# A change to a kernel

A Trainium2 kernel in Tile. Each change is traced through the code before it is run; then its result is given, and at the end why.

## The inputs

From the reference program:

~~~python
D_MODEL = 2048
BATCH = 1
SEQ = 512
DEPTH = 1
GMLP_WIDTH = 1024
GMLP_GROUPS = 8
GMLP_GROUP_DIM = GMLP_WIDTH // GMLP_GROUPS
CHUNK = 128
ATTN_HEADS = 8
HEAD_DIM = 128
ATTN_WIDTH = ATTN_HEADS * HEAD_DIM
Q_LORA_RANK = 512
IDX_HEADS = 16
IDX_HEAD_DIM = 64
IDX_ROPE_DIM = 32
INDEX_TOPK = 256
QUERY_BLOCK = 128
ROPE_THETA = 10000.0
FFN_HIDDEN = -(-8 * D_MODEL // (3 * 256)) * 256
N_MOD = 6
NORM_EPS = 1e-6
COL_UV = 0
COL_QLAT = COL_UV + 2 * GMLP_WIDTH
COL_K = COL_QLAT + Q_LORA_RANK
COL_V = COL_K + ATTN_WIDTH
COL_KIDX = COL_V + ATTN_WIDTH
COL_IDXW = COL_KIDX + IDX_HEAD_DIM
COL_GATE = COL_IDXW + IDX_HEADS
IN_COLS = COL_GATE + 2 * D_MODEL
kernel_name = "hybrid_gmlp_dsa_gated_block"
_drawn_inputs = setup_inputs
def setup_inputs(seed: int = 0) -> dict:
    key = jax.random.key(seed)
    ks = iter(jax.random.split(key, 32))
    f32 = jnp.float32
    def nrm(shape, scale):
        return jax.random.normal(next(ks), shape, f32) * scale
    def gain(shape):
        return 1.0 + 0.1 * jax.random.normal(next(ks), shape, f32)
    L = DEPTH
    return {
        "x": nrm((BATCH, SEQ, D_MODEL), 1.0),
        "c": nrm((BATCH, D_MODEL), 1.0),
        "w_mod": nrm((L, D_MODEL, N_MOD * D_MODEL), 0.5 * D_MODEL ** -0.5),
        "b_mod": nrm((L, N_MOD * D_MODEL), 0.01),
        "g_pre_mix": gain((L, D_MODEL)),
        "g_post_mix": gain((L, D_MODEL)),
        "w_in": nrm((L, D_MODEL, IN_COLS), D_MODEL ** -0.5),
        "gmlp_ln_g": gain((L, GMLP_WIDTH)),
        "gmlp_ln_b": nrm((L, GMLP_WIDTH), 0.02),
        "gmlp_w_s": nrm((L, GMLP_GROUPS, CHUNK, CHUNK), CHUNK ** -0.5),
        "gmlp_b_s": gain((L, GMLP_GROUPS, CHUNK)),
        "q_lat_norm_g": gain((L, Q_LORA_RANK)),
        "w_q_up": nrm((L, Q_LORA_RANK, ATTN_WIDTH), Q_LORA_RANK ** -0.5),
        "w_qidx_up": nrm((L, Q_LORA_RANK, IDX_HEADS * IDX_HEAD_DIM), Q_LORA_RANK ** -0.5),
        "kidx_ln_g": gain((L, IDX_HEAD_DIM)),
        "kidx_ln_b": nrm((L, IDX_HEAD_DIM), 0.02),
        "w_proj_a": nrm((L, GMLP_WIDTH, D_MODEL), GMLP_WIDTH ** -0.5),
        "w_proj_b": nrm((L, ATTN_WIDTH, D_MODEL), ATTN_WIDTH ** -0.5),
        "w_out": nrm((L, D_MODEL, D_MODEL), D_MODEL ** -0.5),
        "g_pre_ffn": gain((L, D_MODEL)),
        "g_post_ffn": gain((L, D_MODEL)),
        "w_ffn_gate": nrm((L, D_MODEL, FFN_HIDDEN), D_MODEL ** -0.5),
        "w_ffn_up": nrm((L, D_MODEL, FFN_HIDDEN), D_MODEL ** -0.5),
        "w_ffn_down": nrm((L, FFN_HIDDEN, D_MODEL), FFN_HIDDEN ** -0.5),
    }
def setup_inputs(seed=0):
    import zlib
    import numpy as np
    out = dict(_drawn_inputs(seed))
    spreads = {}
    factors = {'b_mod': 3.15,
     'gmlp_ln_b': 21.95,
     'q_lat_norm_g': 2.831,
     'kidx_ln_g': 3.442,
     'kidx_ln_b': 8.0,
     'gmlp_ln_g': 2.705}
    for name, (base, spread) in spreads.items():
        noise = np.random.default_rng([zlib.crc32(name.encode()), seed]).standard_normal(out[name].shape)
        drawn = base * np.exp(spread * noise) if base else spread * noise
        out[name] = __import__('jax').numpy.asarray(drawn.astype(out[name].dtype))
    for name, factor in factors.items():
        out[name] = (out[name] * factor).astype(out[name].dtype)
    return out
~~~

## The kernel

This version passes the check below. Parts that the changes do not touch are left out, as marked.

~~~python
from contextlib import ExitStack
import numpy as np
import concourse.bass as bass
import concourse.tile as tile
from concourse import mybir
from concourse.masks import make_identity
F32 = mybir.dt.float32
F32R = mybir.dt.float32r
I32 = mybir.dt.int32
AF = mybir.ActivationFunctionType
ALU = mybir.AluOpType
AX = mybir.AxisListType
P = 128
S = 512
D = 2048
KD = D // P
FF = 5632
KF = FF // P
H = 8
HI = 16
HT = 256
EPS = 1e-6
FILL = -3.3e38
MARK = -3.4028e38
NEG = -1e30
DMA_AHEAD = 4
SPLIT_AHEAD = 2
FILL_UNITS = 5
KA = 5
PREP_RATE = 0.6
MODS_M = 20
LAST = 3
EV_SLACK = 0.0
PE_SLACK = 0.3
V_GPM, V_GOM, V_GPF, V_GOF, V_QG, V_LG, V_LB, N_VEC = 0, 16, 32, 48, 64, 68, 76, 84
class Side:
    def __init__(self, name, gen):
        self.name, self.gen, self.hold, self.ready, self.done = name, gen, 0, 0.0, False
        self.kind, self.arg = "ev", 0.0
        self.advance()
    def advance(self):
        try:
            self.kind, self.arg = next(self.gen)
        except StopIteration:
            self.done = True
class Step:
    def __init__(self, src, mm, n=1024, dur=5.2, post=None, pre=None, cost=0.0):
        self.src, self.mm, self.n, self.dur, self.post, self.pre, self.cost = src, mm, n, dur, post, pre, cost
def build(tc, a, out):
    nc = tc.nc
    with ExitStack() as ctx:
        ctx.enter_context(tc.manual_schedule())
        body(ctx, tc, nc, a, out)
def body(ctx, tc, nc, a, out):
    PSUM = bass.MemoryType.PSUM
    sy, gq = nc.sync, nc.gpsimd
    def tt(o, x, y, op):
        nc.vector.tensor_tensor(out=o, in0=x, in1=y, op=op)
    def ts(o, x, s1, op0, s2=None, op1=None):
        kw = {} if op1 is None else {"op1": op1}
        nc.vector.tensor_scalar(out=o, in0=x, scalar1=s1, scalar2=s2, op0=op0, **kw)
    def stt(o, x, s, y, op0, op1, **kw):
        nc.vector.scalar_tensor_tensor(out=o, in0=x, scalar=s, in1=y, op0=op0, op1=op1, **kw)
    def act(o, x, f, **kw):
        nc.scalar.activation(o, x, f, **kw)
    def f32(t):
        return t.bitcast(F32)
    def split(src, h, l):
        nc.scalar.copy(h, src)
        tt(l, src, f32(h), ALU.subtract)
    def pool(name, side="left", **kw):
        return tc.alloc_tile_pool(name=name, bufs=1, side=side, **kw)
    const = ctx.enter_context(tc.tile_pool(name="const", bufs=1))
    wp = ctx.enter_context(tc.tile_pool(name="wp", bufs=1))
    pp = ctx.enter_context(tc.tile_pool(name="pp", bufs=1, space=PSUM))
    drp = ctx.enter_context(tc.tile_pool(name="drp", bufs=1, space=bass.MemoryType.DRAM))
    def ps_mm(name="ps"):
        return pp.tile([P, 512], F32, name=name, tag="mm", bufs=4)
    def ps_aux(name="pa"):
        return pp.tile([P, 512], F32, name=name, tag="aux", bufs=4)
    def banks(name):
        return [ps_mm(name) if i < 4 else ps_aux(name) for i in range(8)]
    plan = []
# ... lines 84 to 86 left out
    def start(name, gen):
        side.append(Side(name, gen))
        side[-1].ready = max(now["ve"], now["pe"]) + 1.0
        side.sort(key=lambda s: s.name in ("mods", "index"))
# ... lines 91 to 106 left out
    def fetch(i):
        raw = wp.tile([P, 1024], F32, name="wraw", tag="wraw", bufs=3)
        sy.dma_start(raw[:, :plan[i].n], plan[i].src)
        loaded[i] = raw
    def load(i):
        pump()
        if not stream and i < len(plan) and i not in loaded:
            fetch(i)
    stream, used = [], {"row": 0}
    def pump():
        while stream:
            what, i = stream[0]
            if what == "w":
                if i >= 3 and i - 3 not in parts:
                    return
                fetch(i)
            else:
                if len(mods.raw) >= used["row"] + 3:
                    return
                mods.load(i)
            stream.pop(0)
    def divide(i):
        if i < len(plan) and i not in parts:
            while i not in loaded:
                load(i)
            st, raw = plan[i], loaded[i]
            h = wp.tile([P, 1024], F32R, name="wh", tag="wh", bufs=3)
            l = wp.tile([P, 1024], F32R, name="wl", tag="wl", bufs=3)
            split(raw[:, :st.n], h[:, :st.n], l[:, :st.n])
            parts[i] = (h, l)
    def ahead():
        return DMA_AHEAD if prepared["n"] == KD else DMA_AHEAD - 1
    def run():
        post, pcost = None, 0.0
        for i, st in enumerate(plan):
            if post:
                post()
# ... lines 144 to 173 left out
        if post:
            post()
    def mm3(ps, wh, wl, xh, xl, first, last):
        nc.tensor.matmul(ps, wl, xh, start=first, stop=False)
        nc.tensor.matmul(ps, wh, xh, start=False, stop=False)
        nc.tensor.matmul(ps, wh, xl, start=False, stop=last)
    def nat3(ps, xh, xl, wh, wl, first, last):
        nc.tensor.matmul(ps, xl, wh, start=first, stop=False)
        nc.tensor.matmul(ps, xh, wh, start=False, stop=False)
        nc.tensor.matmul(ps, xh, wl, start=False, stop=last)
    ident = const.tile([P, P], F32, name="ident")
    make_identity(nc, ident)
    ones = const.tile([P, P], F32, name="ones")
    nc.vector.memset(ones, 1.0)
    eps = const.tile([P, 1], F32, name="eps")
    nc.vector.memset(eps, EPS)
    vec = const.tile([P, N_VEC], F32, name="vec")
    bmod = const.tile([P, 96], F32, name="bmod")
    macc = const.tile([P, 2, 96], F32, name="macc")
    mod = const.tile([P, 96], F32, name="mod")
    gsm = const.tile([P, KD], F32, name="gsm")
    gsf = const.tile([P, KD], F32, name="gsf")
    gg = const.tile([P, 32], F32, name="gg")
    q_d = drp.tile([H, P, S], F32, name="q_d")
    k_d = drp.tile([H, P, S], F32, name="k_d")
    kn_d = drp.tile([8, P, 512], F32, name="kn_d")
    v_d = drp.tile([H, P, 4, P], F32, name="v_d")
    qi_d = drp.tile([3, 4, P, 512], F32R, name="qi_d")
    x1_d = drp.tile([4, P, D], F32, name="x1_d")
    gg_d = drp.tile([32, P], F32, name="gg_d")
    xpool = pool("xpool")
    Xh = xpool.tile([P, 2, KD, HT], F32R, name="Xh")
    Xl = xpool.tile([P, 2, KD, HT], F32R, name="Xl")
    def two(t):
        return t.rearrange("p (a t) -> p a t", a=2)
    def xm(t, k):
        return t[:, :, k, :]
    def xs(t, k, tok):
        return t[:, tok // 2, k, (tok % 2) * P:(tok % 2) * P + P]
    def rstd_cols(acc, nt):
        pc = ps_aux("pc")
        for t in range(nt):
            nc.tensor.matmul(pc[:, t:t + 1], acc[:, t * P:(t + 1) * P], ones[:, 0:1], start=True, stop=True)
        return pc
    def rstd_of(pc, nt, n, pl):
        r = pl.tile([P, 4], F32, name="rs", tag="rs", bufs=1)
        act(r[:, :nt], pc[:, :nt], AF.Sqrt, bias=eps[:, 0:1], scale=1.0 / n)
        nc.vector.reciprocal(out=r[:, :nt], in_=r[:, :nt])
        return r
    def row_of(r, nt):
        pb = ps_aux("pb")
        for t in range(nt):
            nc.tensor.matmul(pb[:, t * P:(t + 1) * P], r[:, t:t + 1].to_broadcast([P, P]), ident, start=True, stop=True)
        return pb
    def rstd_row(acc, nt, n, pl):
        return row_of(rstd_of(rstd_cols(acc, nt), nt, n, pl), nt)
    class Mods:
        def __init__(self, name, side_, queue, bufs):
            self.pool, self.queue, self.bufs = pool(name, side_), queue, bufs
            self.cb = self.pool.tile([P, D], F32, name="cb")
            self.raw = {}
        def load(self, i):
            self.raw[i] = []
            for hf in range(2):
                w = self.pool.tile([P, 1024], F32, name="modw", tag="modw", bufs=self.bufs)
                self.queue.dma_start(w, a["w_mod"][i, :, hf * 1024:(hf + 1) * 1024])
                self.raw[i].append(w)
        def half(self, i, hf):
            w = self.raw[i][hf]
            stt(w, w, 1.0, self.cb[:, hf * 1024:(hf + 1) * 1024], ALU.mult, ALU.mult, accum_out=macc[:, hf, i:i + 1])
        def end(self, i):
            stt(mod[:, i:i + 1], macc[:, 0, i:i + 1], macc[:, 1, i:i + 1], bmod[:, i:i + 1], ALU.add, ALU.add)
        def gen(self, rows, cost=2.0):
            rows = list(rows)
            if rows:
                self.load(rows[0])
            for n, i in enumerate(rows):
                for hf in range(2):
                    yield "ev", cost
                    self.half(i, hf)
                self.end(i)
                if n + 1 < len(rows):
                    self.load(rows[n + 1])
    gp = pool("gp", "right")
    vg = gp.tile([P, 4, 1024], F32, name="vg")
    u = gp.tile([P, 8, S], F32, name="u")
    mods = Mods("mp", "left", sy, 6)
    stp = pool("stp")
    xt = [stp.tile([P, 4, S], F32, name=f"xt{g}") for g in range(4)]
    rx = stp.tile([P, S], F32, name="rx")
    def xk(k):
        return xt[k // 4][:, k % 4, :]
    def row(i):
        mods.half(i, 0)
        mods.half(i, 1)
        mods.end(i)
        used["row"] += 1
        pump()
    def begin():
        crow = vg[0:1, 0:2, :].rearrange("p a n -> p (a n)")
        sy.dma_start(crow, a["c"].rearrange("(o n) -> o n", o=1))
        for g in range(4):
            sy.dma_start(xt[g], a["xt"][g])
            if g == 1:
                sy.dma_start(bmod, a["b_mod"])
                sy.dma_start(vec, a["vec"])
        stream.extend([("r", 16), ("r", 0), ("w", 0)])
        n, f, i = 1, 0.0, 1
        while n < KD:
            f += 1.0 if i < KA else PREP_RATE
            while f >= 1.0 and n < KD:
                stream.extend([("r", 16 + n), ("r", n)])
                n, f = n + 1, f - 1.0
            stream.append(("w", i))
            i += 1
        pump()
        pcs = []
        for i in range(4):
            pcs.append(ps_mm("pc"))
            nc.tensor.matmul(pcs[i], ones[0:1, :], crow[:, i * 512:(i + 1) * 512], start=True, stop=True)
        sums = [u[:, 4, :], u[:, 5, :]]
        for k in range(KD):
            if k in (6, 10):
                for i in range(2):
                    i += (k - 6) // 2
                    nc.scalar.copy(mods.cb[:, i * 512:(i + 1) * 512], pcs[i])
            sq = sums[k] if k < 2 else stp.tile([P, S], F32, name="sq", tag="sq", bufs=3)
            act(sq, xk(k), AF.Square)
            if k >= 2:
                tt(sums[k % 2], sums[k % 2], sq, ALU.add)
        tt(sums[0], sums[0], sums[1], ALU.add)
        pc = rstd_cols(sums[0], 4)
        row(16)
        r = rstd_of(pc, 4, D, stp)
        row(0)
        pb = row_of(r, 4)
        tt(xk(0), xk(0), pb, ALU.mult)
        nc.scalar.copy(rx, pb)
    def prep(k):
        if k:
            row(k)
        stt(gsm[:, k:k + 1], mod[:, 16 + k:17 + k], 1.0, vec[:, V_GPM + k:V_GPM + k + 1], ALU.add, ALU.mult)
        act(xk(k), xk(k), AF.Identity, bias=mod[:, k:k + 1], scale=gsm[:, k:k + 1])
        nc.scalar.copy(xm(Xh, k), two(xk(k)))
        if k and k + 1 < KD:
            mods.half(17 + k, 0)
        tt(xm(Xl, k), two(xk(k)), f32(xm(Xh, k)), ALU.subtract)
        if k == 0:
            divide(0)
            mods.half(17 + k, 0)
        if k + 1 < KD:
            mods.half(17 + k, 1)
            mods.end(17 + k)
            used["row"] += 1
            pump()
            tt(xk(k + 1), xk(k + 1), rx, ALU.mult)
    cur = {}
    def natural8(w, key, ks, first, last, post=None, pre=None):
        for k in ks:
            def mm(h, l, k=k):
                if k == first:
                    cur[key] = banks(key)
                for c in range(2):
                    for t in range(4):
                        nat3(cur[key][c * 4 + t], xs(Xh, k, t), xs(Xl, k, t), h[:, c * 512:(c + 1) * 512],
                             l[:, c * 512:(c + 1) * 512], k == first, k == last)
            plan.append(Step(a[w][k], mm, post=post if k == last else None,
                             pre=(lambda k=k: pre(k)) if pre else None))
    def feats8(w, key, ks, first, last, post=None, pre=None):
        for k in ks:
            def mm(h, l, k=k):
                if k == first:
                    cur[key] = banks(key)
                for m in range(8):
                    mm3(two(cur[key][m]), h[:, m * P:(m + 1) * P], l[:, m * P:(m + 1) * P], xm(Xh, k), xm(Xl, k),
                        k == first, k == last)
            plan.append(Step(a[w][k], mm, post=post if k == last else None,
                             pre=(lambda k=k: pre(k)) if pre else None))
    def natural4(src, key, nk, lhs, toks, done, pre=None):
        for kk in range(nk // 2):
            def mm(h, l, kk=kk):
                if kk == 0:
                    cur[key] = {t: ps_mm(key) for t in toks}
                for j in range(2):
                    k = 2 * kk + j
                    for t in toks:
                        xh, xl = lhs(k, t)
                        nat3(cur[key][t], xh, xl, h[:, j * 512:(j + 1) * 512], l[:, j * 512:(j + 1) * 512],
                             k == 0, k == nk - 1)
# ... lines 363 to 365 left out
    def ftile(src, ng, xh, xl, bank, done, m=P, n=S, pre=None):
        key = {}
        for g in range(ng):
            def mm(h, l, g=g):
                if g == 0:
                    key["ps"] = bank()
                o = two(key["ps"][:m]) if n == S else key["ps"][:m, :n]
                for j in range(8):
                    k = g * 8 + j
                    mm3(o, h[:, j * m:(j + 1) * m], l[:, j * m:(j + 1) * m], xh(k), xl(k), k == 0, k == ng * 8 - 1)
            plan.append(Step(src(g), mm, n=8 * m, dur=5.2 * n / S, pre=pre if g == 0 else None,
                             post=(lambda: done(key["ps"])) if g == ng - 1 else None))
    def hx(k):
        return xm(Xh, k)
    def lx(k):
        return xm(Xl, k)
    def xlhs(k, t):
        return xs(Xh, k, t), xs(Xl, k, t)
    def prep_by(n):
        while prepared["n"] < min(n, KD):
            prep(prepared["n"])
            prepared["n"] += 1
            if prepared["n"] == KD:
                start("mods", mods.gen(range(32, 32 + MODS_M)))
    def prep_rate(k, n):
        prepared["f"] += n
        while prepared["f"] >= 1.0:
            prepared["f"] -= 1.0
            prep_by(prepared["n"] + 1)
        prep_by(k + 2)
    def gv_half():
        for i in range(8):
            nc.scalar.copy(vg[:, i % 4, (i // 4) * 512:(i // 4) * 512 + 512], cur["gps"][i])
    def u_half():
        for i in range(8):
            nc.scalar.copy(u[:, i, :], cur["ups"][i])
    gw = {}
    def rope(pl, dst, src, heads, half, c, s):
        x1, x2 = src[:, :, 0:half], src[:, :, half:2 * half]
        tm = [pl.tile([P, 256], F32, name=f"rt{i}", tag=f"rt{i}", bufs=1) for i in range(4)]
        t1, t2, t3, t4 = [t[:, :heads * half].rearrange("p (h d) -> p h d", d=half) for t in tm]
        tt(t1, x2, s, ALU.mult)
        tt(t3, x1, c, ALU.mult)
        tt(t2, x1, s, ALU.mult)
        tt(t4, x2, c, ALU.mult)
        tt(dst[:, :, 0:half], t3, t1, ALU.subtract)
        tt(dst[:, :, half:2 * half], t4, t2, ALU.add)
    def tables(pl, *names):
        t = {}
        for n in names:
            t[n] = pl.tile([P, 4, 64 if n[3] == "q" else 16], F32, name=n)
            gq.dma_start(t[n], a[n])
        return t
    def rope_q(pl, tab, dst, src, t):
        rope(pl, dst.rearrange("p (h d) -> p h d", d=P), src.rearrange("p (h d) -> p h d", d=P), 4, 64,
             tab["cosq"][:, t:t + 1, :].to_broadcast([P, 4, 64]), tab["sinq"][:, t:t + 1, :].to_broadcast([P, 4, 64]))
    kx = {}
    def k_out():
# ... lines 424 to 427 left out
        for i in range(8):
            e.append(p.tile([P, 512], F32, name=f"kx{i}"))
# ... lines 430 to 433 left out
        def chain():
            for i in range(8):
                yield "ev", 2.2
                rope_q(p, tab, e[i], e[i], i % 4)
                gq.dma_start(kn_d[i], e[i])
        start("krope", chain())
        g = gw["p"] = pool("gw", "right")
        gw["bs"] = g.tile([P, 8, P], F32, name="bs")
        gw["ws"] = g.tile([P, 8, P], F32, name="ws")
        gw["trw"] = g.tile([P, P], F32, name="trw")
# ... lines 444 to 449 left out
    def gv_end():
# ... lines 451 to 454 left out
        def ln():
            yield "ev", 2.0
            mk = g.tile([P, P], I32, name="mk")
            zero = g.tile([P, P], F32, name="zero")
# ... lines 459 to 462 left out
            mv = g.tile([P, 4, 2], F32, name="gmv")
            for t in range(4):
                act(vg[:, t, :], vg[:, t, :], AF.Gelu_apprx_tanh)
                yield "ev", 1.4
                st = g.tile([P, 2, 6], F32, name="gst", tag="gst", bufs=2)
# ... lines 468 to 470 left out
            sd = g.tile([P, 4], F32, name="gsd")
            rs = g.tile([P, 4], F32, name="grs")
# ... lines 473 to 480 left out
    def u_end():
# ... lines 482 to 485 left out
        ya["h"] = ya["p"].tile([P, 8, S], F32R, name="ya_h")
        ya["l"] = ya["p"].tile([P, 8, S], F32R, name="ya_l")
# ... lines 488 to 490 left out
        def sv():
            act(u[:, 0, :], u[:, 0, :], AF.Gelu_apprx_tanh)
            for w in range(8):
# ... lines 494 to 503 left out
                t0 = g.tile([P, P], F32, name="t0", tag="t0", bufs=1)
                stt(t0, rw[:, :P], vec[:, V_LB + w:V_LB + w + 1], bs[:, w, :], ALU.mult, ALU.add)
                t1 = g.tile([P, 4, P], F32, name="t1", tag="t1", bufs=1)
# ... lines 507 to 515 left out
    def ql_start():
        ql["g0"] = pool("gap0")
        ql["mg"] = [ql["g0"].tile([P, S], F32, name=f"mg{j}") for j in range(3)]
        p = ql["p"] = pool("qlp")
        ql["h"] = p.tile([P, 4, S], F32R, name="qlh")
        ql["l"] = p.tile([P, 4, S], F32R, name="qll")
        tp = ql["tp"] = pool("qtp", "right")
        ql["ac"] = tp.tile([P, S], F32, name="qac")
        ql["raw"] = ql["mg"][:3] + [tp.tile([P, S], F32, name="qraw")]
    def ql_done(m):
        def done(ps):
            raw = ql["raw"][m]
            nc.scalar.copy(raw, ps)
            if m == 0:
                act(ql["ac"], raw, AF.Square)
            else:
                sq = ql["tp"].tile([P, S], F32, name="qsq", tag="qsq", bufs=1)
                act(sq, raw, AF.Square)
                tt(ql["ac"], ql["ac"], sq, ALU.add)
            if m == 3:
                start("qln", qln())
# ... lines 537 to 553 left out
    M = {}
    def m_start():
# ... lines 556 to 559 left out
        M["bias"] = [b.tile([P, P * (i + 1)], F32, name=f"bias{i}") for i in range(4)]
        kk = M["kkp"] = pool("kkp", "right")
        M["tri"] = kk.tile([P, P], F32, name="tri")
        M["idxw"] = kk.tile([P, 4, HI], F32, name="idxw")
        M["kk_h"] = kk.tile([P, S], F32R, name="kk_h")
        M["kk_l"] = kk.tile([P, S], F32R, name="kk_l")
        M["kip"] = pool("kip", "right")
        p = M["p"] = pool("kvp")
        for n in ("kidx_ln_g", "kidx_ln_b"):
            M[n] = p.tile([P, 64], F32, name=n)
# ... lines 570 to 572 left out
    def to_heads(dst_d, c, t, ps):
        o = M["p"].tile([P, 512], F32, name="kT", tag="kT", bufs=2)
        nc.scalar.copy(o, ps)
        gq.dma_start(dst_d[c * 4:(c + 1) * 4, :, t * P:(t + 1) * P].rearrange("h p t -> p h t"),
                     o.rearrange("p (h t) -> p h t", t=P))
    def ki_done(ps):
        kiT = ql["tp"].tile([P, S], F32, name="kiT", tag="qsq", bufs=1)[:80]
        nc.scalar.copy(kiT, ps[:80])
        def chain():
            while any(s.name in ("sv", "qln") and not s.done for s in side):
                yield "wait", 0.0
            yield "pe", 1
# ... lines 585 to 589 left out
            start("kt", kt_chain())
            yield "next", 0.0
            yield "ev", 3.5
            kv = kin.rearrange("p (t d) -> p t d", d=P)
            ts(M["idxw"], kv[:, :, 64:80], float(HI ** -0.5 * 64 ** -0.5), ALU.mult)
            mv = p.tile([P, 4, 2], F32, name="kmv")
            for t in range(4):
                st = p.tile([P, 6], F32, name="kst", tag="kst", bufs=2)
                nc.vector.bn_stats(out=st, in_=kv[:, t, 0:64])
                nc.vector.bn_aggr(out=mv[:, t, :], in_=st)
            sd = p.tile([P, 4], F32, name="ksd")
            rs = p.tile([P, 4], F32, name="krs")
            act(sd, mv[:, :, 1], AF.Sqrt, bias=eps[:, 0:1], scale=1.0)
            kn = M["kip"].tile([P, 4, 64], F32, name="kn")
            for t in range(4):
                ts(kn[:, t, :], kv[:, t, 0:64], mv[:, t, 0:1], ALU.subtract)
            nc.vector.reciprocal(out=rs, in_=sd)
            for t in range(4):
                stt(kn[:, t, :], kn[:, t, :], rs[:, t:t + 1], M["kidx_ln_g"], ALU.mult, ALU.mult)
            tt(kn, kn, M["kidx_ln_b"][:, None, :].to_broadcast([P, 4, 64]), ALU.add)
            yield "ev", 4.0
            rope(p, kn, kn, 4, 16, M["cosi"], M["sini"])
            h = M["kip"].tile([P, 4, 64], F32R, name="knh")
            nc.scalar.copy(h, kn)
            two_ = [M["kip"].tile([P, 4, 2, 64], F32, name=f"ks{i}") for i in range(2)]
            for i in range(2):
                nc.scalar.copy(two_[0][:, :, i, :], f32(h))
            tt(two_[1][:, :, 0, :], kn, f32(h), ALU.subtract)
            nc.vector.tensor_copy(two_[1][:, :, 1, :], two_[1][:, :, 0, :])
            yield "pe", 2
            pt = [ps_aux("kt") for _ in range(2)]
# ... lines 621 to 628 left out
        def kt_chain():
            x, p = {}, M["p"]
            def fetch(i):
                if i < 8:
                    x[i] = p.tile([P, 512], F32, name="kn", tag="kn", bufs=2)
                    gq.dma_start(x[i], kn_d[i])
            fetch(0)
            yield "next", 0.0
            yield "next", 0.0
            for i in range(8):
                fetch(i + 1)
                yield "next", 0.0
                yield "pe", 1
                pt = ps_aux("kt")
                for hh in range(4):
                    nc.tensor.transpose(pt[:, hh * P:(hh + 1) * P], x[i][:, hh * P:(hh + 1) * P], ident)
                yield "ev", 0.1
                to_heads(k_d, i // 4, i % 4, pt)
        start("ki", chain())
    ftile(lambda g: a["w_ki"][g], 2, hx, lx, ps_aux, ki_done, m=80)
    def evac(ps):
        if "p" not in M:
            drain("ki")
        out_ = {}
        for n, t in enumerate(ps):
            out_[t] = M["p"].tile([P, 512], F32, name="kev", tag="kev", bufs=4)
            nc.scalar.copy(out_[t], ps[t])
        return out_
    def rope_heads(dst_d, c, last=False):
        def done(ps):
# ... lines 659 to 661 left out
            def chain():
                for t0 in range(0, 4, 2):
                    rs = []
                    for t in range(t0, t0 + 2):
                        yield "ev", 2.2
                        x = p.tile([P, 512], F32, name="krope", tag="krope", bufs=3)
# ... lines 668 to 681 left out
    def v_done(c):
        def done(ps):
            for t, e in evac(ps).items():
                gq.dma_start(v_d[c * 4:(c + 1) * 4, :, t, :].rearrange("h p d -> p h d"),
                             e.rearrange("p (h d) -> p h d", d=P))
        return done
    def qi_done(c):
        def done(ps):
# ... lines 690 to 692 left out
            def chain():
                for t in ps:
# ... lines 695 to 699 left out
                    for g in range(2):
                        q = p.tile([P, 512], F32R, name="qs", tag="krope", bufs=3)
# ... lines 702 to 712 left out
                    for g in range(2):
                        o = p.tile([P, 512], F32R, name="qiT", tag="kT", bufs=2)
# ... lines 715 to 721 left out
    def qlhs(k, t):
        return ql["h"][:, k, t * P:(t + 1) * P], ql["l"][:, k, t * P:(t + 1) * P]
    def index():
        def me():
            return [s for s in side if s.name == "index"][0]
        while "ki" not in M:
            yield "wait", 0.0
        bias, tri = M["bias"], M["tri"]
        ix = M["ixp"] = pool("ixp", "right")
        nc.vector.tensor_copy(bias[0], tri)
        low = ix.tile([P, P], F32, name="low")
        ts(low, tri, FILL / NEG, ALU.mult)
        m8 = ix.tile([P, 4, 8], F32, name="m8")
        todo = [(i, c * 2 + g) for c in range(2) for i in (3, 2, 1) for g in range(2)]
        gran = {}
        def fetch(n):
            if n < len(todo) and n not in gran and f"qi{todo[n][1] // 2}" in M:
                i, g = todo[n]
                gran[n] = ix.tile([P, 512], F32R, name="qT", tag="qT", bufs=2)
                gq.dma_start(gran[n], qi_d[i - 1, g])
        for c in range(2):
# ... lines 743 to 747 left out
            for n, i in enumerate((3, 2, 1)):
                w, acc = P * (i + 1), bias[i]
                h = 0
                while h < 8:
# ... lines 752 to 763 left out
                    for q in pl:
                        rl = ix.tile([P, S], F32, name="rl", tag="rl", bufs=3)
# ... lines 766 to 783 left out
    def chunk(w, c, nk, lhs, toks, done, pre=None):
        natural4(lambda kk: a[w][c, kk], f"{w}{c}", nk, lhs, toks, done, pre)
    G = {}
    def g_start():
# ... lines 788 to 793 left out
        ql["mg"] += [G["gap"].tile([P, S], F32, name=f"mg{j}") for j in range(3, 14)]
        G["ybp"] = pool("ybp")
        G["yb"] = G["ybp"].tile([P, 8, S], F32, name="yb")
# ... lines 797 to 804 left out
        ql["mg"] += [g2.tile([P, S], F32, name=f"mg{j}") for j in range(14, KD)]
# ... lines 806 to 808 left out
    def attention():
        at = G["atp"] = pool("atp", "right")
        bias = M["bias"]
        units = [(h, pr) for h in range(H) for pr in ((0, 3), (1, 2))]
        hd, soft, trans, yps = {}, {}, {}, {}
        def fetch(h):
            if h < H:
                t = [at.tile([P, S], F32, name=n, tag=n, bufs=2) for n in ("qh", "kh", "vh")]
                gq.dma_start(t[0], q_d[h])
                gq.dma_start(t[1], k_d[h])
                gq.dma_start(t[2].rearrange("p (t d) -> p t d", d=P), v_d[h])
                hd[h] = t
        def parts_(pr):
            return [(pr[0], 0), (pr[1], P * (pr[0] + 1))]
        def values(n):
            h, pr = units[n]
            if pr[0] == 0:
                yps[h] = ps_mm("yp")
            pT, vh = trans.pop(n), hd[h][2]
            for i, o in parts_(pr):
                for w in range(i + 1):
                    nc.tensor.matmul(yps[h][:, i * P:(i + 1) * P], vh[:, w * P:(w + 1) * P],
                                     pT[:, o + w * P:o + (w + 1) * P], start=(w == 0), stop=(w == i))
# ... lines 832 to 834 left out
        for s in range(len(units) + 2):
# ... lines 836 to 857 left out
            if s < len(units):
                pr = units[s][1]
                sc = soft[s] = at.tile([P, 640], F32, name="sc", tag="sc", bufs=2)
                mx = at.tile([P, 2], F32, name="mx", tag="mx", bufs=2)
                sm = at.tile([P, 2], F32, name="sm", tag="sm", bufs=2)
# ... lines 863 to 871 left out
            if 1 <= s <= len(units):
                n = s - 1
                pT = trans[n] = at.tile([P, 640], F32, name="pT", tag="pT", bufs=2)
# ... lines 875 to 881 left out
    def gate(w, j, dst, pre=None):
        ftile(lambda g: a[w][j, g], 2, hx, lx, ps_mm, lambda ps: act(dst(), ps, AF.Tanh, scale=0.5), pre=pre)
    def project(w, j, dst, pre=None):
        def done(ps):
            stt(dst(), dst(), 1.0, ps, ALU.add, ALU.mult)
            if w == "w_proj_b":
                tt(ql["mg"][j], ql["mg"][j], dst(), ALU.add)
                merged(j)
        ftile(lambda g: a[w][j], 1, lambda k: two(ya["h"][:, k, :]), lambda k: two(ya["l"][:, k, :]), ps_mm, done,
              pre=pre)
    def gated_a(j):
        gate("w_ga", j, lambda j=j: ql["mg"][j])
        project("w_proj_a", j, lambda j=j: ql["mg"][j])
    gated_a(0)
    chunk("w_qi", 0, 4, qlhs, range(1, 4), qi_done(0))
# ... lines 897 to 902 left out
    for j in range(2, KD):
        gated_a(j)
    gb = {}
    def gb_of(j):
        def tile_():
            if j not in gb:
                gb[j] = G["gbp"].tile([P, S], F32, name="gb", tag="gb", bufs=4)
            return gb[j]
        return tile_
    def b_start():
        drain("after")
        for h in range(H):
            split(G["yb"][:, h, :], ya["h"][:, h, :], ya["l"][:, h, :])
        G["ybp"].release()
        G["gbp"] = pool("gbp")
    def merged(j):
        if j == KD - 4:
            start("merge", merge_all())
        elif j > KD - 4:
            split(two(ql["mg"][j]), xm(Xh, j), xm(Xl, j))
    def merge_all():
        for j in range(KD - 3):
            yield "ev", 0.7
            split(two(ql["mg"][j]), xm(Xh, j), xm(Xl, j))
    first = True
    for j in list(range(KD - 3, KD)) + list(range(KD - 3)):
        gate("w_gb", j, gb_of(j), pre=b_start if first else None)
        first = False
        if j < KD - 3:
            project("w_proj_b", j, gb_of(j))
    for j in range(KD - 3, KD):
        project("w_proj_b", j, gb_of(j))
    O = {}
    def o_start():
        drain("merge", "mods")
        G["mods"].pool.release()
        G["g2"].release()
        G["gbp"].release()
        G["gap"].release()
        ql["g0"].release()
        ya["p"].release()
        O["p"] = p = pool("op")
        O["fp"] = [pool("fp0", "right")]
        stt(gg[:, 0:16], mod[:, 32:48], 0.5, vec[:, V_GOM:V_GOM + 16], ALU.mult, ALU.mult)
        tt(gg[:, 16:32], mod[:, 80:96], vec[:, V_GOF:V_GOF + 16], ALU.mult)
        stt(gsf, mod[:, 64:80], 1.0, vec[:, V_GPF:V_GPF + 16], ALU.add, ALU.mult)
        O["row"] = p.tile([P, D], F32, name="ggrow")
        def rows():
            yield "pe", 1
            pg = ps_aux("pg")
            nc.tensor.transpose(pg[:32, :P], gg, ident)
            yield "ev", 0.1
            e = p.tile([32, P], F32, name="gge")
            nc.scalar.copy(e, pg[:32, :P])
            gq.dma_start(gg_d, e)
            gq.dma_start(O["row"], gg_d[0:16].rearrange("a b -> (a b)").partition_broadcast(P))
        start("rows", rows())
    def mix_start(hf):
        p = O["p"]
        O["mix", hf] = p.tile([P, 2, D], F32, name="mix", tag="mix", bufs=2)
        O["ssq", hf] = p.tile([P, 2, 4], F32, name="ssq", tag="ssq", bufs=2)
    def x_load(hf, i):
        if i == 0:
            drain("mix")
            O["x", hf] = O["p"].tile([P, 2, D], F32, name="xn", tag="xn", bufs=1)
        t, c = i // 4, (i % 4) * 512
        gq.dma_start(O["x", hf][:, t, c:c + 512], a["x"][hf * 2 + t, :, c:c + 512])
    def mix_done(hf, g):
        mix, ssq = O["mix", hf], O["ssq", hf]
        for t in range(2):
            for c in range(2):
                ps, o = O["ps"][t, c], g * 1024 + c * 512
                junk = O["p"].tile([P, 512], F32, name="junk", tag="junk", bufs=2)
                act(junk, ps, AF.Square, scale=0.5, accum_out=ssq[:, t, g * 2 + c:g * 2 + c + 1])
                tt(mix[:, t, o:o + 512], ps, O["row"][:, o:o + 512], ALU.mult)
        if g == 1:
            start("mix", mix_chain(hf))
    def sum_of(ssq, p):
        s = p.tile([P, 1], F32, name="rc", tag="rc", bufs=4)
        nc.vector.reduce_sum(out=s, in_=ssq, axis=AX.X)
        return s
    def root(s):
        act(s, s, AF.Sqrt, bias=eps[:, 0:1], scale=1.0 / D)
    def inv(s):
        nc.vector.reciprocal(out=s, in_=s)
    def mix_chain(hf):
        p, mix, ssq, xn = O["p"], O["mix", hf], O["ssq", hf], O["x", hf]
        ss2 = p.tile([P, 2, 2], F32, name="ss2", tag="ss2", bufs=2)
        def part(x, t, c):
            return x[:, t, c * 1024:(c + 1) * 1024]
        def add(t, c):
            stt(part(mix, t, c), part(mix, t, c), r[t], part(xn, t, c), ALU.mult, ALU.add)
        def square(t, c):
            junk = p.tile([P, 1024], F32, name="junk2", tag="junk2", bufs=1)
            act(junk, part(mix, t, c), AF.Square, accum_out=ss2[:, t, c:c + 1])
            gq.dma_start(x1_d[hf * 2 + t][:, c * 1024:(c + 1) * 1024], part(mix, t, c))
        def norm(t):
            for c in range(2):
                act(part(xn, t, c), part(mix, t, c), AF.Copy, scale=r2[t][:, 0:1])
# ... lines 1002 to 1034 left out
        for kk in range(0, KD, 4):
# ... lines 1036 to 1041 left out
            for j in range(4):
                yield "ev", 0.4
                k = kk + j
                h2 = p.tile([P, HT], F32, name="h2", tag="h2", bufs=2)
                act(h2, pt[j // 2][:, (j % 2) * HT:(j % 2) * HT + HT], AF.Identity, bias=mod[:, 48 + k:49 + k],
                    scale=gsf[:, k:k + 1])
                nc.scalar.copy(Xh[:, hf, k, :], h2)
                tt(Xl[:, hf, k, :], h2, f32(Xh[:, hf, k, :]), ALU.subtract)
    for hf in range(2):
        for g in range(2):
            for k in range(KD):
                def mm(h, l, hf=hf, g=g, k=k):
                    if k == 0:
                        O["ps"] = {(t, c): ps_mm("po") for t in range(2) for c in range(2)}
                    for t in range(2):
                        for c in range(2):
                            nat3(O["ps"][t, c], xs(Xh, k, hf * 2 + t), xs(Xl, k, hf * 2 + t),
                                 h[:, c * 512:(c + 1) * 512], l[:, c * 512:(c + 1) * 512], k == 0, k == KD - 1)
                def pre(hf=hf, g=g, k=k):
                    if hf == 0 and g == 0 and k == 0:
                        o_start()
                    if g == 0 and k == 8:
                        mix_start(hf)
                    if g == 1 and k < 8:
                        x_load(hf, k)
                plan.append(Step(a["w_out"][g, k], mm, dur=2.6, pre=pre,
                                 post=(lambda hf=hf, g=g: mix_done(hf, g)) if k == KD - 1 else None))
    hid = {}
    def hid_of(j):
        if j not in hid:
            hid[j] = O["fp"][-1].tile([P, S], F32, name=f"hid{j}")
        return hid[j]
    def unit(j, hf, pre=None):
        n, o = (S, 0) if hf is None else (HT, hf * HT)
        sg = {}
        def gate_done(ps):
            sg[0] = O["fp"][0].tile([P, S], F32, name="sg", tag="sg", bufs=2)
            act(sg[0][:, :n], ps[:, :n], AF.Silu)
        def up_done(ps):
            tt(hid_of(j)[:, o:o + n], sg[0][:, :n], ps[:, :n], ALU.mult)
        xh = hx if hf is None else lambda k: Xh[:, hf, k, :]
        xl = lx if hf is None else lambda k: Xl[:, hf, k, :]
        ftile(lambda g: a["w_ffn_gate"][j, g], 2, xh, xl, ps_mm, gate_done, n=n, pre=pre)
        ftile(lambda g: a["w_ffn_up"][j, g], 2, xh, xl, ps_mm, up_done, n=n)
    def f_start():
        drain("mix")
        O["p"].release()
        O["fp"].append(pool("fp1", "right"))
    for j in range(FILL_UNITS):
        unit(j, 0)
    for j in range(FILL_UNITS):
        unit(j, 1, f_start if j == 0 else None)
    for j in range(FILL_UNITS, KF):
        unit(j, None)
    E = {}
    def d_start():
        xpool.release()
        p = E["p"] = pool("dp")
        E["row"] = p.tile([P, D], F32, name="frow")
        gq.dma_start(E["row"], gg_d[16:32].rearrange("a b -> (a b)").partition_broadcast(P))
        E["f"] = p.tile([P, 4, 1024], F32, name="fo")
        E["x1"] = p.tile([P, 4, D], F32, name="x1")
        E["ssq"] = p.tile([P, 4, 4], F32, name="fssq")
    def d_split(k):
        hh = E["p"].tile([P, S], F32R, name="hh", tag="hh", bufs=3)
        hl = E["p"].tile([P, S], F32R, name="hl", tag="hl", bufs=3)
        split(hid[k], hh, hl)
        E[k] = hh, hl
    def f_of(t, g, c):
        return E["f"][:, t, c * 512:(c + 1) * 512] if g == 0 else hid[t * 2 + c]
    def d_evac(t, g):
        for c in range(2):
            ps = E["ps"][t, c]
            o = g * 1024 + c * 512
            junk = E["p"].tile([P, 512], F32, name="junk", tag="junk", bufs=2)
            act(junk, ps, AF.Square, accum_out=E["ssq"][:, t, g * 2 + c:g * 2 + c + 1])
            tt(f_of(t, g, c), ps, E["row"][:, o:o + 512], ALU.mult)
    def d_mm(t, k, h, l):
        hh, hl = E[k]
        for c in range(2):
            nat3(E["ps"][t, c], hh[:, t * P:(t + 1) * P], hl[:, t * P:(t + 1) * P], h[:, c * 512:(c + 1) * 512],
                 l[:, c * 512:(c + 1) * 512], k == 0, k == KF - 1)
    def d_end(t):
        d_evac(t, 1)
        r = sum_of(E["ssq"][:, t, :], E["p"])
        root(r)
        inv(r)
        f, o = E["f"][:, t, :], out[t]
        stt(f, f, r, E["x1"][:, t, :1024], ALU.mult, ALU.add)
        sy.dma_start(o[:, :1024], f)
        for c in range(2):
            f, n = f_of(t, 1, c), 1024 + c * 512
            stt(f, f, r, E["x1"][:, t, n:n + 512], ALU.mult, ALU.add)
            sy.dma_start(o[:, n:n + 512], f)
    for g in range(2):
        for k in range(KF):
            def mm(h, l, g=g, k=k):
                if k == 0:
                    b = banks("dn")
                    E["ps"] = {(t, c): b[t * 2 + c] for t in range(4) for c in range(2)}
                if g == 0 or k < KF - LAST:
                    for t in range(4):
                        d_mm(t, k, h, l)
                    return
                E["w", k] = h, l
                for t in range(4 if k == KF - 1 else 0):
                    for kk in range(KF - LAST, KF):
                        d_mm(t, kk, *E["w", kk])
                    d_end(t)
            def pre(g=g, k=k):
                if g == 0 and k == 0:
                    d_start()
                    d_split(0)
                    d_split(1)
                if k + 2 < KF:
                    d_split(k + 2)
                elif g == 0:
                    d_split(k + 2 - KF)
                if g == 1 and k == 4:
                    for t in range(4):
                        gq.dma_start(E["x1"][:, t, :], x1_d[t])
            def post(g=g):
                for t in range(4):
                    d_evac(t, 0)
            plan.append(Step(a["w_ffn_down"][g, k], mm, pre=pre, post=post if g == 0 and k == KF - 1 else None))
    begin()
    prep_by(1)
    run()
    E["p"].release()
    O["fp"][1].release()
    O["fp"][0].release()
def _rope(seq, dim):
    inv = (np.float32(1.0) / (np.float32(10000.0) ** (np.arange(0, dim, 2, dtype=np.float32) / np.float32(dim))))
    ang = np.arange(seq, dtype=np.float32)[:, None] * inv.astype(np.float32)[None, :]
    return np.cos(ang), np.sin(ang)
def _tiles(w, g=8, m=P):
    K, M = w.shape
    return w.reshape(K // (P * g), g, P, M // m, m).transpose(3, 0, 2, 1, 4).reshape(M // m, K // (P * g), P, g * m)
def _col(v, n):
    return np.asarray(v).reshape(n, P).T
# ... lines 1182 to 1221 left out
def program(shapes):
    import concourse.bacc as bacc
    nc = bacc.Bacc("TRN2", target_bir_lowering=False, num_devices=1)
    aps = {n: nc.dram_tensor(f"in_{n}_dram", s, F32, kind="ExternalInput").ap() for n, s in shapes.items()}
    out = nc.dram_tensor("out_0_dram", (4, P, D), F32, kind="ExternalOutput").ap()
    with tile.TileContext(nc) as tc:
        build(tc, aps, out)
    return nc
def kernel(**inputs):
    from concourse.bass_utils import run_bass_kernel_spmd
    arrays = layout(inputs)
    nc = program({n: v.shape for n, v in arrays.items()})
    r = run_bass_kernel_spmd(nc, [{f"in_{n}_dram": v for n, v in arrays.items()}], core_ids=[0])
    got = np.asarray(r.results[0]["out_0_dram"])
    return np.ascontiguousarray(got.reshape(1, S, D))
~~~

## The check

Each version is built for the chip and then run in the instruction-level simulator with its race detector on. The run must end, and the outputs must be finite and agree with the reference within bounds. A version can fail by a data race, a semaphore race, a deadlock, NaN or inf, wrong values, a read of memory that it has not written, or a refusal by the build. The simulator fills memory that was never written with NaN and refuses most reads of bytes that still belong to an earlier tile. Tile gives a tile its slot at its first write; tiles of one tag take their slots in the order in which the code first writes them, while other ready work may be reordered; a deadlock over slots is found when the kernel is built.

## Change 1, to the kernel above

~~~diff
--- before.py
+++ after.py
@@ -29,7 +29,7 @@
 KA = 5
 PREP_RATE = 0.6
 MODS_M = 20
-LAST = 3
+LAST = 4
 EV_SLACK = 0.0
 PE_SLACK = 0.3
 V_GPM, V_GOM, V_GPF, V_GOF, V_QG, V_LG, V_LB, N_VEC = 0, 16, 32, 48, 64, 68, 76, 84
@@ -130,8 +130,9 @@
             while i not in loaded:
                 load(i)
             st, raw = plan[i], loaded[i]
-            h = wp.tile([P, 1024], F32R, name="wh", tag="wh", bufs=3)
-            l = wp.tile([P, 1024], F32R, name="wl", tag="wl", bufs=3)
+            p, n = (wp, 3) if i < len(plan) - LAST + 3 else (E["p"], LAST - 3)
+            h = p.tile([P, 1024], F32R, name="wh", tag="wh", bufs=n)
+            l = p.tile([P, 1024], F32R, name="wl", tag="wl", bufs=n)
             split(raw[:, :st.n], h[:, :st.n], l[:, :st.n])
             parts[i] = (h, l)
     def ahead():
@@ -327,7 +328,7 @@
             used["row"] += 1
             pump()
             tt(xk(k + 1), xk(k + 1), rx, ALU.mult)
-    cur = {}
+    cur, E = {}, {}
     def natural8(w, key, ks, first, last, post=None, pre=None):
         for k in ks:
             def mm(h, l, k=k):
@@ -589,7 +590,7 @@
             p = M["p"]
             start("kt", kt_chain())
             yield "next", 0.0
-            yield "ev", 3.5
+            yield "ev", 2.2
             kv = kin.rearrange("p (t d) -> p t d", d=P)
             ts(M["idxw"], kv[:, :, 64:80], float(HI ** -0.5 * 64 ** -0.5), ALU.mult)
             mv = p.tile([P, 4, 2], F32, name="kmv")
@@ -603,12 +604,14 @@
             kn = M["kip"].tile([P, 4, 64], F32, name="kn")
             for t in range(4):
                 ts(kn[:, t, :], kv[:, t, 0:64], mv[:, t, 0:1], ALU.subtract)
+            yield "next", 1.4
             nc.vector.reciprocal(out=rs, in_=sd)
             for t in range(4):
                 stt(kn[:, t, :], kn[:, t, :], rs[:, t:t + 1], M["kidx_ln_g"], ALU.mult, ALU.mult)
             tt(kn, kn, M["kidx_ln_b"][:, None, :].to_broadcast([P, 4, 64]), ALU.add)
-            yield "ev", 4.0
+            yield "next", 1.0
             rope(p, kn, kn, 4, 16, M["cosi"], M["sini"])
+            yield "next", 1.0
             h = M["kip"].tile([P, 4, 64], F32R, name="knh")
             nc.scalar.copy(h, kn)
             two_ = [M["kip"].tile([P, 4, 2, 64], F32, name=f"ks{i}") for i in range(2)]
@@ -906,7 +909,7 @@
     def gb_of(j):
         def tile_():
             if j not in gb:
-                gb[j] = G["gbp"].tile([P, S], F32, name="gb", tag="gb", bufs=4)
+                gb[j] = G["gbp"].tile([P, S], F32, name="gb", tag="gb", bufs=6)
             return gb[j]
         return tile_
     def b_start():
@@ -916,21 +919,21 @@
         G["ybp"].release()
         G["gbp"] = pool("gbp")
     def merged(j):
-        if j == KD - 4:
+        if j == KD - 6:
             start("merge", merge_all())
-        elif j > KD - 4:
+        elif j > KD - 6:
             split(two(ql["mg"][j]), xm(Xh, j), xm(Xl, j))
     def merge_all():
-        for j in range(KD - 3):
+        for j in range(KD - 5):
             yield "ev", 0.7
             split(two(ql["mg"][j]), xm(Xh, j), xm(Xl, j))
     first = True
-    for j in list(range(KD - 3, KD)) + list(range(KD - 3)):
+    for j in list(range(KD - 5, KD)) + list(range(KD - 5)):
         gate("w_gb", j, gb_of(j), pre=b_start if first else None)
         first = False
-        if j < KD - 3:
+        if j < KD - 5:
             project("w_proj_b", j, gb_of(j))
-    for j in range(KD - 3, KD):
+    for j in range(KD - 5, KD):
         project("w_proj_b", j, gb_of(j))
     O = {}
     def o_start():
@@ -1062,8 +1065,8 @@
                         o_start()
                     if g == 0 and k == 8:
                         mix_start(hf)
-                    if g == 1 and k < 8:
-                        x_load(hf, k)
+                    if g == 1 and 4 <= k < 12:
+                        x_load(hf, k - 4)
                 plan.append(Step(a["w_out"][g, k], mm, dur=2.6, pre=pre,
                                  post=(lambda hf=hf, g=g: mix_done(hf, g)) if k == KD - 1 else None))
     hid = {}
@@ -1092,47 +1095,52 @@
     for j in range(FILL_UNITS):
         unit(j, 1, f_start if j == 0 else None)
     for j in range(FILL_UNITS, KF):
-        unit(j, None)
-    E = {}
+        unit(j, None, (lambda: d_split(0)) if j == KF - 1 else None)
     def d_start():
         xpool.release()
         p = E["p"] = pool("dp")
         E["row"] = p.tile([P, D], F32, name="frow")
         gq.dma_start(E["row"], gg_d[16:32].rearrange("a b -> (a b)").partition_broadcast(P))
         E["f"] = p.tile([P, 4, 1024], F32, name="fo")
-        E["x1"] = p.tile([P, 4, D], F32, name="x1")
         E["ssq"] = p.tile([P, 4, 4], F32, name="fssq")
+        E["sum"] = p.tile([P, 4], F32, name="fsum")
     def d_split(k):
-        hh = E["p"].tile([P, S], F32R, name="hh", tag="hh", bufs=3)
-        hl = E["p"].tile([P, S], F32R, name="hl", tag="hl", bufs=3)
+        p, n = (E["p"], LAST) if "p" in E else (O["fp"][1], 1)
+        hh = p.tile([P, S], F32R, name="hh", tag="hh", bufs=n)
+        hl = p.tile([P, S], F32R, name="hl", tag="hl", bufs=n)
         split(hid[k], hh, hl)
         E[k] = hh, hl
     def f_of(t, g, c):
         return E["f"][:, t, c * 512:(c + 1) * 512] if g == 0 else hid[t * 2 + c]
-    def d_evac(t, g):
-        for c in range(2):
-            ps = E["ps"][t, c]
-            o = g * 1024 + c * 512
-            junk = E["p"].tile([P, 512], F32, name="junk", tag="junk", bufs=2)
-            act(junk, ps, AF.Square, accum_out=E["ssq"][:, t, g * 2 + c:g * 2 + c + 1])
-            tt(f_of(t, g, c), ps, E["row"][:, o:o + 512], ALU.mult)
-    def d_mm(t, k, h, l):
+    def x1_of(t, c):
+        return hid[8 + t * 4 + c]
+    def d_evac(t, g, c):
+        ps = E["ps"][t, c]
+        o = g * 1024 + c * 512
+        junk = E["p"].tile([P, 512], F32, name="junk", tag="junk", bufs=2)
+        act(junk, ps, AF.Square, accum_out=E["ssq"][:, t, g * 2 + c:g * 2 + c + 1])
+        tt(f_of(t, g, c), ps, E["row"][:, o:o + 512], ALU.mult)
+    def d_mm(t, c, k, h, l):
         hh, hl = E[k]
-        for c in range(2):
-            nat3(E["ps"][t, c], hh[:, t * P:(t + 1) * P], hl[:, t * P:(t + 1) * P], h[:, c * 512:(c + 1) * 512],
-                 l[:, c * 512:(c + 1) * 512], k == 0, k == KF - 1)
+        nat3(E["ps"][t, c], hh[:, t * P:(t + 1) * P], hl[:, t * P:(t + 1) * P], h[:, c * 512:(c + 1) * 512],
+             l[:, c * 512:(c + 1) * 512], k == 0, k == KF - 1)
+    def d_add(t, c, r):
+        f, o = f_of(t, c // 2, c % 2), c * 512
+        stt(f, f, r, x1_of(t, c), ALU.mult, ALU.add)
+        sy.dma_start(out[t][:, o:o + 512], f)
     def d_end(t):
-        d_evac(t, 1)
-        r = sum_of(E["ssq"][:, t, :], E["p"])
-        root(r)
+        r = E["p"].tile([P, 1], F32, name="rd", tag="rd", bufs=4)
+        act(r, E["ssq"][:, t, 3:4], AF.Sqrt, bias=E["sum"][:, t:t + 1], scale=1.0 / D)
+        for late in E.pop("late", ()):
+            d_add(*late)
         inv(r)
-        f, o = E["f"][:, t, :], out[t]
-        stt(f, f, r, E["x1"][:, t, :1024], ALU.mult, ALU.add)
-        sy.dma_start(o[:, :1024], f)
-        for c in range(2):
-            f, n = f_of(t, 1, c), 1024 + c * 512
-            stt(f, f, r, E["x1"][:, t, n:n + 512], ALU.mult, ALU.add)
-            sy.dma_start(o[:, n:n + 512], f)
+        for c in range(4 if t == 3 else 2):
+            d_add(t, c, r)
+        E["late"] = [(t, c, r) for c in range(2, 4)]
+    def d_sum(t):
+        s = E["sum"][:, t:t + 1]
+        nc.vector.reduce_sum(out=s, in_=E["ssq"][:, t, 0:3], axis=AX.X)
+        ts(s, s, 1.0 / D, ALU.mult, EPS, ALU.add)
     for g in range(2):
         for k in range(KF):
             def mm(h, l, g=g, k=k):
@@ -1141,28 +1149,33 @@
                     E["ps"] = {(t, c): b[t * 2 + c] for t in range(4) for c in range(2)}
                 if g == 0 or k < KF - LAST:
                     for t in range(4):
-                        d_mm(t, k, h, l)
+                        for c in range(2):
+                            d_mm(t, c, k, h, l)
                     return
                 E["w", k] = h, l
                 for t in range(4 if k == KF - 1 else 0):
-                    for kk in range(KF - LAST, KF):
-                        d_mm(t, kk, *E["w", kk])
+                    ks = range(KF - LAST, KF)
+                    for c, kk in [(c, kk) for c in range(2) for kk in ks] if t else [(c, kk) for kk in ks for c in range(2)]:
+                        d_mm(t, c, kk, *E["w", kk])
+                    d_evac(t, 1, 0)
+                    d_sum(t)
+                    d_evac(t, 1, 1)
                     d_end(t)
             def pre(g=g, k=k):
                 if g == 0 and k == 0:
                     d_start()
-                    d_split(0)
                     d_split(1)
                 if k + 2 < KF:
                     d_split(k + 2)
                 elif g == 0:
                     d_split(k + 2 - KF)
-                if g == 1 and k == 4:
-                    for t in range(4):
-                        gq.dma_start(E["x1"][:, t, :], x1_d[t])
+                if g == 1 and k in range(26, 30):
+                    for c in range(4):
+                        gq.dma_start(x1_of(k - 26, c), x1_d[k - 26][:, c * 512:(c + 1) * 512])
             def post(g=g):
                 for t in range(4):
-                    d_evac(t, 0)
+                    for c in range(2):
+                        d_evac(t, 0, c)
             plan.append(Step(a["w_ffn_down"][g, k], mm, pre=pre, post=post if g == 0 and k == KF - 1 else None))
     begin()
     prep_by(1)
~~~

### Trace

1. The diff, hunk by hunk.
 - `LAST` goes from 3 to 4.
 - `divide` takes `wh`/`wl` of the last plan entry from `E["p"]`, with `bufs` of `LAST - 3` = 1.
 - `E` is created beside `cur`.
 - The `ki` chain gets other yields around `kn`, `sd`, `rope` and `knh`.
 - Tag `gb` gets 6 slots, and five gates rather than three run first. `merged`/`merge_all` move with them.
 - `x_load` moves from steps 0..7 to steps 4..11.
 - The last FFN unit gets `d_split(0)` as its `pre`.
 - `x1` leaves `dp`, and `hid[8..23]` hold it. `fsum` and `rd` are new, and `hh`/`hl` get 4 slots (1 in `fp1`).
 - `d_evac`, `d_mm` and `d_add` work on (t, c), `d_end` and `d_sum` on t, and late adds are deferred.
 - The last mm and the x1 loads change.

2. Weight slots. With `i < len(plan) - LAST + 3`, which is `i < len(plan) - 1`, only g=1, k=43 uses `dp`. Steps 40, 41 and 42 take the three `wp` slots left by 37, 38 and 39. Could 39 be a held step? `k < KF - LAST` is 39 < 40, so its matmuls run at once and free the slot. Steps 40..42 only store `E["w", k] = h, l`, and 43 has its own slot, so four live pairs have four places. `E["p"]` is set in `d_start` at g=0, k=0, long before the last entry is divided. The conditional evaluates `E["p"]` only for that entry. `E` is bound beside `cur`, before `begin()` and `run()` are called.

3. `hh`/`hl`. The first call, `d_split(0)`, runs as the `pre` of the gate of unit 43. "p" is not in `E`, so the tiles come from `O["fp"][1]`, appended by `f_start` at unit 0's second half. `hid[0]` was written by both halves of unit 0. At g=0, k=0 `d_start` makes `dp`, then `d_split(1)` and `d_split(2)` take two of its four slots, and `E[0]` still names the `fp1` pair. A middle trip, k=20, splits 22 while 20 and 21 live. At g=0, k=42 and 43, `d_split(0)` and `d_split(1)` come again, now from `dp`. At g=1, k=41, `d_split(43)` needs a fourth slot beside 40, 41 and 42; the occupant before it is 39, whose matmuls are already in the program. All four live to step 43, matching `bufs=n` with n = `LAST`.

4. Space. In the FFN, in KiB: `xpool` 64, `wp` 12 + 24 = 36, `fp0` 5·2 + 2·2 = 14, `fp1` 39·2 + 4 = 82, `const` about 3.5. That makes about 199.5 against the roughly 208 usable that the Trainium skill's SBUF page gives, some 8 to spare. Later `dp` holds 8 + 16 + 16 + 4 + 8 = 52 plus small tiles, less than the old 72. `gbp` grows from 8 to 12, created right after `ybp` (16) is released, so it is smaller than what it follows.

5. `gb`. Gates 11..15 hold five slots, and gate 0 takes the sixth. `project(0)` reads it in `stt` and `tt`, after which gate 1 needs a slot. Does it get the one gate 0 used, rather than 11's? Slots come from a free pool, and only gate 0's is free then, so order of first write (11..15, 0, 1, ...) never waits on 11. Projects 11..15 follow at the end and allocate nothing. `merged(10)` starts `merge_all` over 0..10; 11..15 split directly. Together that is 0..15, each once. Does a split overwrite `Xh` before a gate reads it? Gate 10 is the last reader of the old `Xh` and precedes project 10. `o_start` drains "merge" before `w_out` reads it.

6. `x_load`. k=4..11 gives i=0..7, so t = 0, 1 and four columns each: all eight blocks. i=0 drains "mix" and allocates `xn`, before the other seven use it. The consumer `mix_chain(hf)` starts from the post of k=15. For hf=1, the earlier chain is still drained at k=4, before FFN units read `Xh[:, 0]`.

7. The `ki` chain. `sd` is written before the new yield and `reciprocal` reads it after. `kn` is written in place across yields, with no tile of `rope` held over one, since `rt0..3` are allocated and consumed inside one call. The kind "next" is already yielded by this chain; how `run` treats its argument is left out, as are the lines that make `kin` and close the chain. No printed line changes the order of this chain's own data accesses.

8. x1 in `hid`. `x1_of(t, c)` is `hid[8 + 4t + c]`, 8 to 23; each is [128, 512], matching the 512-column DMA. Are they still needed at g=1, k=26? The last reader is `d_split(23)`, issued in `pre(21)`. The copy and subtract there are Tile-tracked reads, so the DMA write waits on both engines. `f_of(t, 1, c)` uses `hid[0..7]`, split last at `pre(5)`: disjoint. t = `k - 26` covers 0..3 and c 0..3, so all sixteen are written before `d_add`. `x1_d` was written by `square` in `mix_chain`, drained at `f_start`.

9. PSUM. Each (t, c) has its own bank of eight. For t=0 the order is kk outer; for t=1..3 it is c outer. In each bank k runs 40, 41, 42, 43, with stop at 43 and start only at 0. `d_evac(t, 1, 0)` follows all matmuls of row t. While it reads, TensorE writes other banks, so the collision of a TensorE write with a read, which the Trainium skill's PSUM page describes, does not arise. At the g=0 end, `post` runs `d_evac(t, 0, c)` with the old `E["ps"]`, before g=1, k=0 replaces it.

10. The norm. `ssq` columns 0 and 1 come from g=0, column 2 from `d_evac(t, 1, 0)`; `d_sum` adds exactly those, then gives sum/D + EPS. Column 3 is written by `d_evac(t, 1, 1)`. `act(r, ssq[3], Sqrt, bias=sum, scale=1/D)` gives sqrt(total/D + EPS), the old value. A [P,1] bias is legal by the Trainium skill's ScalarE page. Sum column t is written by both vector operations before that read, and Tile puts the waits in.

11. Late adds. At t=0 `E.pop("late", ())` is empty; adds c=0, 1 run, and (0,2), (0,3) are kept with r of t=0, already inverted. At t=1 they run before `inv` of the new r. At t=3 the adds of t=2 run, then c=0..3. That is sixteen blocks, each once; the last `late` list is dropped harmlessly because c=2, 3 were done. `rd` has four slots for four values. `d_add` maps c=0, 1 to `fo` columns and c=2, 3 to `hid[2t + c - 2]`, with output column c·512 the same as x1's. All `stt` operands start at partition 0, so the two-quadrant hazard is absent.

12. Weighing. No printed line shows a fault. The riskiest new access is the DMA of x1 into `hid[8..23]`; it closes on `d_split(k + 2)`, which reads 23 at k=21, five steps before `k in range(26, 30)`. What remains open is the unseen handling of "next" and pool releases around the `ki` chain. The forecast is a pass.

Verdict before the run: it passes the check (chance of passing: 88 in 100).

### Result

The version passed the check.

## Why change 1 passed

A near version deadlocked:

~~~text
DeadlockException: Deadlock detected!
Tile hh_19162 (needed by I-19164, InstTensorCopy from kernel.py::69) is waiting for a slot of tag 'hh' (without tag= or offset=, a tile's tag is its name) of pool 'dp' (bufs=3); all of that tag's slots are held by hh_19084, hh_19118, hh_19152.
If the tiles on a line above must be live at the same time, raise bufs= for their tag or give some of them another tag.
  line 1246, in kernel: nc = program({n: v.shape for n, v in arrays.items()})
  line 1240, in program: with tile.TileContext(nc) as tc:
~~~

From that version to this one:

~~~diff
--- before.py
+++ after.py
@@ -30,5 +30,5 @@
 PREP_RATE = 0.6
 MODS_M = 20
-LAST = 5
+LAST = 4
 EV_SLACK = 0.0
 PE_SLACK = 0.3
@@ -1106,5 +1106,5 @@
         E["sum"] = p.tile([P, 4], F32, name="fsum")
     def d_split(k):
-        p, n = (E["p"], 3) if "p" in E else (O["fp"][1], 1)
+        p, n = (E["p"], LAST) if "p" in E else (O["fp"][1], 1)
         hh = p.tile([P, S], F32R, name="hh", tag="hh", bufs=n)
         hl = p.tile([P, S], F32R, name="hl", tag="hl", bufs=n)
~~~

The near version breaks at the slots of tag `hh` at the end of g=1. `if g == 0 or k < KF - LAST` (KF = 44) makes steps 40 to 42 of g=1 only store `E["w", k] = h, l`, and the matmuls of steps 40 to 43 are all issued at step 43. Meanwhile `pre` goes on calling `d_split(k + 2)`, so the `hh`/`hl` pairs for 40, 41, 42 and 43 must live together. `p, n = (E["p"], LAST) if "p" in E else (O["fp"][1], 1)` gives exactly four slots. `d_split(43)` reuses the slot of 39, whose matmuls step 39 issued at once.

The near version kept 3 slots with `LAST = 5`, which holds back steps 39 to 43. The message names tag `hh` of pool `dp` with `bufs=3`, all held by three tiles. By the code these are likely the pairs of 39, 40 and 41, and the waiting tile is likely that of `d_split(42)` in `pre` of step 40, since their readers come only at step 43. The build found this, so there was no program.

The rule comes from the message: tiles of one tag that are live together need as many slots. The weight pairs follow it as well: 40 to 42 in `wp`, 43 in `dp`. No chip run is shown.

The trace in hindsight. The forecast was right. Step 3 decided it: it counted four live `hh`/`hl` pairs against `bufs=n` with n = `LAST`, and showed that the slot of 39 is free for 43. Step 2 did the same for the weights. Step 12 called the x1 DMA into `hid[8..23]` the riskiest access, while the near version's run points at the slots of step 3; both were closed by printed lines. Step 7 rested on left-out lines: `run`'s handling of "next" and part of the `ki` chain. The pass settles that doubt for the simulator only.

To carry over. When a change holds back more final steps before their matmuls, count every tag whose tiles those steps keep live, operands as well as weights, against its `bufs`, at the last allocation before the first deferred reader.
